# A change to a kernel

A Trainium2 kernel in raw Bass. Each change is traced through the code before it is run; then its result is given, and at the end why.

## The inputs

From the reference program:

~~~python
D_MODEL = 1024
BATCH = 1
SEQ = 256
DEPTH = 2
N_HEADS = 16
HEAD_DIM = D_MODEL // N_HEADS
N_KV_GROUPS = 4
HEADS_PER_GROUP = N_HEADS // N_KV_GROUPS
N_BRANCH = 3
CMP_LEN = 32
CMP_STRIDE = 16
CMP_HIDDEN = 4 * HEAD_DIM
SLC_LEN = 64
SLC_TOP_N = 16
WINDOW = 512
Q_BLOCK = 64
D_FF = 2816
CONV_WIDTH = 3
RMS_EPS = 1e-6
NEG_INF = -1e30
FORCE_SCORE = 1e30
GRID_W = 64
CTX_LEN = 256
N_MIXERS = 3
Q_BLOCK_2 = 128
ROPE_BASE = 10000.0
NORM_EPS = 1e-6
DIFF_DH = 64
DIFF_HEADS = D_MODEL // (2 * DIFF_DH)
GQA_DH = 128
GQA_HEADS = D_MODEL // GQA_DH
GQA_KV_HEADS = max(GQA_HEADS // 4, 1)
GQA_GROUP = GQA_HEADS // GQA_KV_HEADS
GLA_HEADS = 4
GLA_DK = D_MODEL // 2
GLA_DV = D_MODEL
GLA_DK_H = GLA_DK // GLA_HEADS
GLA_DV_H = GLA_DV // GLA_HEADS
GLA_GATE_RANK = 16
GLA_TAU = 16.0
GLA_CHUNK = 64
FFN_HIDDEN = ((8 * D_MODEL // 3 + 255) // 256) * 256
N_A = len(range(0, DEPTH, N_MIXERS))
N_B = len(range(1, DEPTH, N_MIXERS))
N_C = len(range(2, DEPTH, N_MIXERS))
def setup_inputs(seed=0):
    out = dict(first_inputs(seed))
    for name, value in second_inputs(seed + 1).items():
        if name != "x":
            out[name + "_2"] = value
    return out
def setup_inputs(seed=0):
    import zlib
    import numpy as np
    out = dict(_drawn_inputs(seed))
    spreads = {}
    factors = {'ada_b': 2.814,
     'kv_norm_g': 3.07,
     'kv_ada_b': 8.0,
     'cmp_pos': 3.199,
     'ada_b_2': 5.0,
     'norm1_g_2': 8.0,
     'norm2_g_2': 8.0,
     'diff_q_norm_2': 8.0,
     'diff_k_norm_2': 8.0,
     'diff_lambda_q1_2': 64.0,
     'diff_lambda_k1_2': 64.0,
     'diff_lambda_q2_2': 8.0,
     'diff_lambda_k2_2': 8.0,
     'diff_subln_2': 8.0,
     'gqa_q_norm_2': 8.0,
     'gqa_k_norm_2': 8.0}
    for name, (base, spread) in spreads.items():
        noise = np.random.default_rng([zlib.crc32(name.encode()), seed]).standard_normal(out[name].shape)
        drawn = base * np.exp(spread * noise) if base else spread * noise
        out[name] = jnp.asarray(drawn.astype(out[name].dtype))
    for name, factor in factors.items():
        out[name] = (out[name] * factor).astype(out[name].dtype)
    return out
~~~

## The kernel

This version passes the check below. Parts that the changes do not touch are left out, as marked.

~~~python
from contextlib import ExitStack, contextmanager
import concourse.bass as bass
import numpy as np
from concourse import mybir
F32 = mybir.dt.float32
F32R = mybir.dt.float32r
ALU = mybir.AluOpType
ACT = mybir.ActivationFunctionType
AX_X = mybir.AxisListType.X
P = 128
D = 1024
KC = D // P
# ... lines 13 to 24 left out
CMP_LEN, CMP_STRIDE = 32, 16
N_CMP = (SEQ - CMP_LEN) // CMP_STRIDE + 1
# ... lines 27 to 32 left out
VEC_UNITS = 4
# ... lines 34 to 36 left out
class Tally:
# ... lines 38 to 41 left out
    def done(self, ins, sem, label=None, by=1):
        ins.then_inc(sem, by)
        self.now[sem.name] = self.now.get(sem.name, 0) + by
        if label is not None:
            assert label not in self.marks, label
            self.marks[label] = self.now[sem.name]
    def at(self, label):
        return 1 if self.known is None else self.known[label]
def trace(nc, t, io, out, stop):
    ctx = ExitStack()
    with ctx:
        def sb(name, shape, dt=F32):
            return ctx.enter_context(nc.sbuf_tensor(name, shape, dt))
        def sem(name):
            return ctx.enter_context(nc.semaphore(name))
# ... lines 57 to 66 left out
        diag = sb("diag", [P, 2, 512])
        ident = sb("ident", [P, P])
        ones = sb("ones", [P, P])
        cols = sb("cols", [P, 512])
        modv = sb("modv", [P, 32, 16])
        modc = sb("modc", [P, 3, 16])
# ... lines 73 to 79 left out
        bank_all = ctx.enter_context(nc.psum_tensor("bank", [P, 8, 512], F32))
        bank = [bank_all[:, i, :] for i in range(8)]
        norm_s = sb("norm_s", [P, 8, 8])
        q_scale = sb("q_scale", [P, KC])
        w_landed = [sem(f"w_landed{i}") for i in range(RING)]
        ada_landed = [sem(f"ada_landed{i}") for i in range(ADA_RING)]
        hi_done = sem("hi_done")
        lo_done = sem("lo_done")
        w_used = sem("w_used")
        first_landed = [sem(f"first_landed{n}") for n in range(FIRST)]
        cmp_landed = sem("cmp_landed")
        ada_used = sem("ada_used")
        ada_rowed = sem("ada_rowed")
# ... lines 93 to 98 stand in the diff
        mhi_done = sem("mhi_done")
        mlo_done = sem("mlo_done")
        rows_landed = sem("rows_landed")
        cond_landed = sem("cond_landed")
        x_landed = sem("x_landed")
        late_landed = sem("late_landed")
        tables_landed = sem("tables_landed")
        lam_landed = sem("lam_landed")
        pe_s = sem("pe_s")
        dve_s = sem("dve_s")
        act_s = sem("act_s")
        pool_s = sem("pool_s")
        stored = sem("stored")
# ... lines 112 to 135 left out
        def rv(v):
            return v if v < CMP_AT else v + 1
        def made_by_dve(m):
            return [v for s in subs if s["dv"] for v in range(s["v"], s["v"] + s["nvec"]) if rv(v) < m]
        def rowed(m):
            return m + 1 - len(made_by_dve(m))
        def ring_free(n):
            m = n // VEC_UNITS
            v = m if m < CMP_AT else m - 1
# ... lines 145 to 150 stand in the diff
            return VECS.index(s["v0"] + j)
        def bias_col(p):
            v = VECS[p]
            if v < 9:
                return col_at["ada_b"] + v * KC
            if v < 11:
                return col_at["kv_ada_b"] + (v - 9) * KC
            if v < 20:
                return col_at["ada_b"] + (v - 2) * KC
# ... lines 160 to 173 left out
        def add(kind, w_in, w_out, T, nvec, v0, g_pre, g_post, weight, steps, parts, bsteps, Td=None):
            hb, slots = (2048, 0) if len(subs) in (4, 5, 6) else (0, 0 if (Td or T) == 512 else 2048)
            s = dict(n=len(subs), kind=kind, Td=Td or T, hb=hb, slots=slots, A=1 if len(subs) == 4 else 0, xb=0 if T == 256 and len(subs) not in (3, 4) else 4, cs=(1, 0) if kind == "diff" else (0, 1),
                     ks=[3, 4, 5, 6, 7, 0, 1, 2] if kind == "diff" else list(range(KC)), w_in=w_in, w_out=w_out, T=T, v=N["vec"], nvec=nvec, v0=v0, dv=len(subs) in (0, 1, 2, 4, 6, 8), u=N["unit"], c=N["chunk"],
                     b=N["bstep"], sc=N["silu"], sb=list(N["step"]), g_pre=g_pre, g_post=g_post, weight=weight,
                     post=g_post is not None, late=4 if nvec == 5 else 1 if kind == "conv" else None, units=steps * parts, bsteps=bsteps)
# ... lines 180 to 188 left out
        subs = []
# ... lines 190 to 201 left out
        subs = subs[:stop]
# ... lines 203 to 212 left out
        def for_b(eng, s, f):
            if s["bsteps"] == FC // 2 and not s["dv"]:
# ... lines 215 to 226 left out
        def has_vec(s, i):
            return s["dv"] or s["nvec"] == 3 or s["nvec"] == 1 and i is None
# ... lines 229 to 245 left out
        def after_kv(s):
            return s["n"] > 0 and subs[s["n"] - 1]["kind"] == "kv"
# ... lines 248 to 252 left out
        flat_diag = diag[:, :, :].rearrange("p h d -> p (h d)")
# ... lines 254 to 258 left out
        flat_astat = astat[:, :, :, :].rearrange("p b k r -> p (b k r)")
# ... lines 260 to 293 left out
        def d_max(J, m_=slice(0, 2)):
            return flat_astat[:, J % 4 * 8:J % 4 * 8 + 2][:, m_]
        def d_coef(J):
            return flat_astat[:, J % 4 * 8 + 2:J % 4 * 8 + 3]
        def d_inv(J):
            return flat_astat[:, J % 4 * 8 + 3:J % 4 * 8 + 4]
# ... lines 300 to 305 left out
        acc = [gate_b[:, 1, :], gate_b[:, 0, :]]
        def streams(vi):
            return 2 if subs[8]["v"] <= vi < subs[8]["v"] + subs[8]["nvec"] else 1
        NEG_LAM = stat[:, 30:31]
        SUBLN = stat[:, 27:28]
        def gate_bank(s, h, c=0):
            if s["kind"] == "diff":
                return bank[2 * c + h]
            return bank[h if s["kind"] in ("nsa", "gqa") else 4 + h if s["kind"] == "conv" else 6 + h]
# ... lines 315 to 343 left out
        def xt_pair(c, k):
            z = (4 + 4 * c + k // 4) % 8
            return bank_all[:, z:z + 3:2, k % 4 * P:(k % 4 + 1) * P]
# ... lines 347 to 349 left out
        def st(kind, tt, j):
# ... lines 351 to 368 left out
        at = [KEEP]
# ... lines 370 to 398 left out
        probs = [a.rearrange("p (r s) -> p r s", r=R) for a in
                 (gate_b[:, 0, :], gate_b[:, 1, :], diag[:, :, :].rearrange("p h d -> p (h d)"),
# ... lines 401 to 422 left out
        def load_rows(eng, some, landed_):
            n = 0
            for at, rows, flat in some:
                done = 0
                while done < rows:
# ... lines 428 to 430 left out
                    eng.dma_start(diag[r:r + k, 0, c:c + P], flat[done:done + k, :]).then_inc(landed_, 16)
# ... lines 432 to 435 left out
        def _(sp):
            def load_unit(u, src, k, i=None, per=0, n=None):
# ... lines 438 to 441 left out
                sp.dma_start(dst, src).then_inc(w_landed[s], 16)
            def load_vec(v, src, j, half, i=None):
                for q in (2 * half, 2 * half + 1):
                    n = rv(v) * VEC_UNITS + q
# ... lines 446 to 455 left out
                    a = src[q * 2 * P:(q + 1) * 2 * P, bass.ds(c0, D)].rearrange("(k p) n -> p k n", p=P)
# ... lines 457 to 463 left out
            for n in range(FIRST):
                src, j = ada_src(n // VEC_UNITS)
                q = n % VEC_UNITS
                a = src[q * 2 * P:(q + 1) * 2 * P, j * D:(j + 1) * D].rearrange("(k p) n -> p k n", p=P)
# ... lines 468 to 472 left out
            def load_cmp(prev, s):
# ... lines 474 to 476 left out
                sp.wait_ge(pe_s, t.at((f"s{prev['n']}", "gate", 0, 1)))
                sp.wait_ge(ada_sum, rv(prev["v"] + prev["nvec"] - 1) + 1)
                sp.wait_ge(act_s, t.at((f"s{s['n']}", "xss", 1, 1)))
                for q in range(2):
                    for kv in range(2):
                        for dst, c, sem_ in cmp_places(q, kv):
                            src = io["cmp_w1"][kv][q * D + c.start * P:q * D + c.stop * P, :].rearrange("(c p) h -> p c h", p=P)
                            sp.dma_start(dst.rearrange("p (c h) -> p c h", h=256), src).then_inc(sem_, 16)
            def load_tables(s):
                w = Wide(s)
                prev = subs[s["n"] - 1]
                sp.wait_ge(pe_s, t.at((f"s{prev['n']}", "gate", prev["Td"] // 256 - 1, 1)))
# ... lines 489 to 491 left out
                for k in range(2):
                    src = io[w.norms[k]][0].partition_broadcast(P).unsqueeze(1).broadcast_to([P, w.hh, w.dh])
                    sp.dma_start(flat_diag[:, 512 + k * 256:768 + k * 256].rearrange("p (h d) -> p h d", d=w.dh),
                                 src).then_inc(tables_landed, 16)
# ... lines 496 to 509 left out
            for s in subs:
                u = s["u"]
                if s["kind"] == "ffn":
                    first = ada_src(s["v"])
                    later = ada_src(s["v"] + 1) if s["nvec"] > 1 else (None, 0)
                    def block3(k0, i):
                        for k in range(3):
# ... lines 517 to 522 left out
                            k_vec = (1, 2) if after_kv(s) and i is None else (0, 2) if s["dv"] else (0, 1)
                            if k in k_vec and has_vec(s, i):
                                src, j0 = first if i is None else (later[0], later[1] - 1)
                                load_vec(s["v"], src, j0, k_vec.index(k), i)
# ... lines 527 to 565 left out
        def _(pool):
            g = nc.gpsimd
            g.memset(ones[:, :], 1.0)
            t.done(g.memset(cond[:, :, :, :], 0.0), pool_s, "ones")
            t.done(g.memset(ident[:, :], 0.0), pool_s, "id0")
            pool.wait_ge(pool_s, t.at("id0"))
            t.done(g.affine_select(out=ident[:, :], in_=ident[:, :], compare_op=ALU.not_equal, fill=1.0, base=0,
                                   pattern=[[-1, P]], channel_multiplier=1), pool_s, "ident")
# ... lines 574 to 611 left out
            def nsa_pool(tag):
                for J, (g_, tt, br, nk) in enumerate(nsa_jobs):
                    pool.wait_ge(dve_s, t.at((tag, "coef", J)))
                    pr = nsa_probs(J)[:, :, 0:nk]
                    cf = n_stat(J, 4).unsqueeze(2).broadcast_to([P, R, nk])
# ... lines 617 to 630 left out
        def _(act):
# ... lines 632 to 663 left out
            def y_stats(s, tt):
                tag = f"s{s['n']}"
                if not s["post"]:
                    return
                for h in range(2):
# ... lines 669 to 671 left out
                    t.done(a.activation(junk(h), y_bank(s["Td"], tt, h)[:, :], ACT.Square, accum_out=st(0, tt, h)),
# ... lines 673 to 675 left out
                t.done(a.activation(st(0, tt, 3), st(0, tt, 1), ACT.Sqrt, scale=1.0 / D, bias=st(0, tt, 2)), act_s, (tag, "root", tt))
            def x_norm(prev, s, tt):
# ... lines 678 to 687 left out
                for h in range(2):
                    if mark is not None:
                        act.wait_ge(dve_s, t.at((mark[0], "x", tt, h)))
                    t.done(a.activation(junk(h), xs[:, tt, h * 512:(h + 1) * 512], ACT.Square, accum_out=st(1, tt, h)),
# ... lines 692 to 694 left out
                t.done(a.activation(st(1, tt, 3), st(1, tt, 1), ACT.Sqrt, scale=1.0 / D, bias=st(1, tt, 2)), act_s, (tag, "xroot", tt))
# ... lines 696 to 698 left out
                t.done(a.activation(xn(tt)[:, 512:1024], xs[:, tt, 512:1024], ACT.Copy, scale=st(1, tt, 4)), act_s, (tag, "xnb", tt))
            def affine(s, k):
                tag = f"s{s['n']}"
                act.wait_ge(pe_s, t.at((tag, "tr", 0, k // 4)))
                t.done(a.activation(h32(s, k, 0), xt(s, 0, k), ACT.Identity, scale=modc[:, s["A"], k:k + 1],
                                    bias=modv[:, mv(s, 0), k:k + 1]), act_s, (tag, "h32", k, 0))
# ... lines 705 to 765 left out
            def table(func):
# ... lines 767 to 770 left out
                else:
                    act.wait_ge(pool_s, t.at("ident"))
                t.done(a.activation(stat[:, 26:27], ident[:, 0:1], func), act_s, ("table", n))
            def gate(s, tag, c):
                for h in range(2):
                    act.wait_ge(pe_s, t.at((tag, "gate", c, h)))
                    t.done(a.copy(gate_b[:, c, h * 512:(h + 1) * 512], gate_bank(s, h, c)[:, :]), act_s, (tag, "gateb", c, h))
            def kv_act(s, tag):
                u = s["u"]
                for n in range(6):
# ... lines 781 to 784 left out
                    if n in (2, 4):
                        for q in range(2):
                            act.wait_ge(*unit_part(s, tag, n, q))
                            for src in range(2):
                                for dst in range(2):
                                    ins = a.copy(kT[64 * dst:64 * dst + 64, n // 2 - 1, 2 * q + src, :],
                                                 bank[2 * (n % 2) + q][64 * src:64 * src + 64, 0:256])
# ... lines 792 to 795 left out
            def cmp_act(j):
# ... lines 797 to 802 left out
                else:
# ... lines 804 to 806 left out
                    t.done(a.mul(vc[0:N_CMP, :], bank[4][0:N_CMP, 0:GROUPS * DH], 0.5), act_s, "cmp_kept")
# ... lines 808 to 848 left out
            def wide_act(s, tag):
# ... lines 850 to 853 left out
                for n in range(s["units"] + 1):
                    if n < s["units"]:
# ... lines 856 to 870 left out
                        if n < w.nk:
# ... lines 872 to 877 left out
                            t.done(a.activation(flat_astat[:, 32:32 + k], flat_astat[:, 16:16 + k], ACT.Sqrt), act_s, (tag, "rroot", n))
                    i = n - 1
                    if 0 <= i < w.nk:
                        act.wait_ge(pe_s, t.at((tag, "ut", i)))
                        for c in range(2):
                            k = w.tiles(i) * P
                            if w.diff and i == 0 and c == 0:
                                act.wait_ge(*ring_free(rv(s["v"] - 1) * VEC_UNITS + 3))
# ... lines 886 to 891 left out
            def diff_act(s, tag, w):
                jobs = diff_jobs
                for J in range(len(jobs) + 4):
# ... lines 895 to 911 left out
                    if J == len(jobs) + 2:
                        gate(s, tag, 0)
# ... lines 914 to 923 left out
                gate(s, tag, 1)
# ... lines 925 to 952 left out
            act.wait_ge(pool_s, t.at("ones"))
# ... lines 954 to 958 left out
            for si, s in enumerate(subs):
# ... lines 960 to 966 left out
                if s["kind"] == "ffn":
                    def step(j, i=None):
# ... lines 969 to 980 left out
                        if after_kv(s) and i is None and j < 3:
# ... lines 982 to 999 left out
                if s["kind"] in ("ffn", "conv"):
                    for k in range(s["Td"] // 256):
                        gate(s, tag, k)
                    if T == 512:
                        mid_split(s, 0)
                def turn_over(j, i):
# ... lines 1006 to 1009 left out
                    if j == 0 and i is None and s["kind"] in ("nsa", "gqa"):
                        gate(s, tag, 0)
# ... lines 1012 to 1018 left out
        def _(dve):
# ... lines 1020 to 1034 left out
            def vec_row(vi, i=None, z=4):
                dve.wait_ge(ada_used, ring_free(rv(vi) * VEC_UNITS + 3)[1] + (0 if i is None else i * VEC_UNITS))
                v.tensor_copy(ada_row[:, :], bank[z][:, :]).then_inc(ada_rowed, 1)
            def vec_col(vi, i=None, z=5, o=0):
                dve.wait_ge(ada_sum, rv(vi) + 1 + (0 if i is None else i))
                src = bank[z][:, o:o + 16].rearrange("p (c s h) -> p s h c", c=4, s=2)
                for st in range(2):
                    if i is None:
                        dst, b = modv[:, vi, 8 * st:8 * st + 8], cols[:, bias_col(vi):bias_col(vi) + 8]
                    else:
                        flat = modv[:, :, :].rearrange("p v c -> p (v c)")
                        dst = flat[:, bass.ds(i * 16 + (vi * 16 + 8 * st), 8)]
                        b = cols[:, bass.ds(i * 8 + bias_col(vi), 8)]
                    ins = v.tensor_tensor(dst.rearrange("p (h c) -> p h c", h=2), src[:, st], b.rearrange("p (h c) -> p h c", h=2), ALU.add)
                ins.then_inc(ada_col, 1)
            def acc_ops(vi, ks, i=None):
                b = 0 if VECS[vi] < 20 else 1
                for kk in ks:
                    q, k = kk // 2, kk % 2
                    n = rv(vi) * VEC_UNITS + q
# ... lines 1055 to 1057 left out
                    if kk == 0:
                        dve.wait_ge(ada_sum, rv(vi) + (0 if i is None else i))
                    else:
                        dve.wait_ge(acc_s, acc_base(vi) + kk + (0 if i is None else i * 8))
                    for c in range(streams(vi)):
                        if kk == 0:
                            ins = v.tensor_scalar(acc[c], w, cond[:, b, kk, c:c + 1], None, ALU.mult)
                        else:
                            ins = v.scalar_tensor_tensor(out=acc[c], in0=w, scalar=cond[:, b, kk, c:c + 1], in1=acc[c], op0=ALU.mult, op1=ALU.add)
# ... lines 1067 to 1074 stand in the diff
                        dst = modv[:, :, :].rearrange("p v c -> p (v c)")[:, bass.ds(i * 16 + ((vi - 1) * 16 + 8 * c), 8)]
                        per = bias_col(vi + 1) - bias_col(vi)
                        b = cols[:, bass.ds(i * per + (bias_col(vi) - per), 8)]
                    ins = v.tensor_tensor(dst, src, b, ALU.add)
                ins.then_inc(ada_col, 1)
            def mod_in(s, tag):
                dve.wait_ge(ada_col, max(rv(mv(s, 0)), rv(mv(s, 1))) + 1)
                for st in range(s["T"] // 256):
                    g = cols[:, s["g_pre"]:s["g_pre"] + 8]
                    t.done(v.scalar_tensor_tensor(out=modc[:, s["A"], 8 * st:8 * st + 8], in0=modv[:, mv(s, 1), 8 * st:8 * st + 8],
                                                  scalar=1.0, in1=g, op0=ALU.add, op1=ALU.mult), dve_s, (tag, "A", st))
            def mean(kind, tt, src, mark):
                dve.wait_ge(act_s, t.at(src))
                t.done(v.tensor_scalar(st(kind, tt, 2), st(kind, tt, 0), 1.0 / D, EPS, ALU.mult, ALU.add), dve_s, mark)
            def inverse(kind, tt, src, mark):
                dve.wait_ge(act_s, t.at(src))
                t.done(v.reciprocal(st(kind, tt, 4), st(kind, tt, 3)), dve_s, mark)
# ... lines 1092 to 1097 left out
            def y_update(s, tt):
                tag, T = f"s{s['n']}", s["Td"]
                dve.wait_ge(act_s, t.at((tag, "gateb", T // 256 - 1, 1)))
                for h in range(2):
                    if tt == 1 and h == 0 and early_upd(s):
                        if s["post"]:
                            mean(0, tt, (tag, "ss", tt, 0), (tag, "mean0", tt))
                        continue
                    if s["post"]:
# ... lines 1107 to 1113 left out
                    if s["post"] and h == 0:
                        mean(0, tt, (tag, "ss", tt, 0), (tag, "mean0", tt))
                if s["post"]:
                    inverse(0, tt, (tag, "root", tt), (tag, "yrstd", tt))
                for h in range(2):
                    x = xs[:, tt, h * 512:(h + 1) * 512]
                    dve.wait_ge(dve_s, t.at((tag, "upd", tt, h)))
                    if s["post"]:
                        t.done(v.scalar_tensor_tensor(out=x, in0=upd(h), scalar=st(0, tt, 4), in1=x, op0=ALU.mult, op1=ALU.add),
# ... lines 1123 to 1125 left out
            def x_norm(s, tt, meanwhile=()):
# ... lines 1127 to 1133 left out
                t.done(v.tensor_scalar(xn(tt)[:, 0:512], xs[:, tt, 0:512], st(1, tt, 4), None, ALU.mult), dve_s, (tag, "xn", tt))
                if tight(s):
                    t.done(v.tensor_scalar(xn(tt)[:, 512:1024], xs[:, tt, 512:1024], st(1, tt, 4), None, ALU.mult), dve_s, (tag, "xnb", tt))
# ... lines 1137 to 1140 left out
            def affine(s, k, tt, src_tag):
# ... lines 1142 to 1149 left out
                t.done(v.tensor_scalar(h32(s, k, tt), xt(s, tt, k), modc[:, s["A"], k:k + 1], modv[:, mv(s, 0), k:k + 1], ALU.mult, ALU.add),
                       dve_s, (tag, "h32", k, tt))
            def affine_pair(s, k, c):
# ... lines 1153 to 1157 left out
                t.done(v.tensor_scalar(h32_pair(k), xt_pair(c, k), modc[:, s["A"], 8 * c + k:8 * c + k + 1],
                                       modv[:, mv(s, 0), 8 * c + k:8 * c + k + 1], ALU.mult, ALU.add), dve_s, (tag, "h32", k, c))
# ... lines 1160 to 1202 left out
                    if second_pairs(s):
                        for k in s["ks"]:
                            lo_pair(s, k, s["cs"][1])
                    split(nu + 1)
            def gate(s, tag, st):
                if st == 0:
                    dve.wait_ge(ada_col, rv(mv(s, 2)) + 1)
                gv = modv[:, mv(s, 2), 8 * st:8 * st + 8]
# ... lines 1211 to 1224 stand in the diff
                    split(u + n + AHEAD)
                    if n in (0, 2) and s["n"] + 1 < len(subs):
                        for k in range(KC):
                            affine(subs[s["n"] + 1], k, n // 2, tag)
                    if n < 2:
                        for q in range(2):
                            dve.wait_ge(*unit_part(s, tag, n, q))
                            for src in range(2):
                                b = bank[2 * (n % 2) + q][64 * src:64 * src + 64, 0:256]
                                v.tensor_copy(kc2[0:64, n, 2 * q + src, 0:256], b)
                                ins = v.tensor_copy(kc2[64:128, n, 2 * q + src, 0:255], b[:, 1:256])
                            t.done(ins, dve_s, (tag, "ev", n, q))
                    if n in (3, 4):
                        kv = n - 3
                        dve.wait_ge(dve_s, t.at((tag, "ev", kv, 1)))
                        for c in range(16):
                            src = kc2[:, kv, :, 2 * c:2 * c + CMP_STRIDE * (N_CMP - 1) + 1:CMP_STRIDE]
                            col = col_at["cmp_pos"] + kv * 16 + c
                            ins = v.tensor_scalar(blk[:, kv, c, :].rearrange("p (g n) -> p g n", g=GROUPS), src,
# ... lines 1244 to 1254 left out
            def cmp_gelu_end():
                dve.wait_ge(act_s, t.at("cmp_tanh"))
                v.scalar_tensor_tensor(out=hg, in0=hx2, scalar=1.0, in1=hx, op0=ALU.add, op1=ALU.mult).then_inc(ada_col, 1)
            def nsa_dve(s, tag):
# ... lines 1259 to 1271 left out
                for J in range(len(jobs) + 3):
                    if J < len(jobs):
# ... lines 1274 to 1283 left out
                        if br == 0:
                            dve.wait_ge(dve_s, t.at((tag, "least", J, R - 1)))
                            least = n_stat(J, 0).unsqueeze(2).broadcast_to([P, R, nk])
# ... lines 1287 to 1294 left out
                    if 0 <= J - 1 < len(jobs):
# ... lines 1296 to 1299 left out
                        if br == 0:
                            t.done(v.reduce_sum(den, nsa_probs(i)[:, :, 0:nk], AX_X), dve_s, (tag, "den", i))
# ... lines 1302 to 1317 left out
            def wide_dve(s, tag):
# ... lines 1319 to 1322 left out
                if w.diff:
# ... lines 1324 to 1326 left out
                    t.done(v.reduce_sum(stat[:, 28:30], lam_in[:, 0:4:2, :], AX_X), dve_s, (tag, "lsum"))
# ... lines 1328 to 1336 left out
                def make_tables(k):
                    cg, sg, gain = w.tables(4 * k)
                    for tt in range(2):
                        cos = flat_diag[:, tt * dh:(tt + 1) * dh].unsqueeze(1).broadcast_to([P, hh, dh])
                        ins = v.tensor_tensor(cg[:, tt * 256:(tt + 1) * 256].rearrange("p (h d) -> p h d", h=hh), cos,
                                              gain.rearrange("p (h d) -> p h d", h=hh), ALU.mult)
                        for a_ in range(2):
                            for part in range(2):
                                o = a_ * 2 * q4 + part * q4
                                out_ = sg[:, tt * 256:(tt + 1) * 256].rearrange("p (h d) -> p h d", h=hh)[:, :, o:o + q4]
                                sin = flat_diag[:, 256 + tt * dh + o:256 + tt * dh + o + q4].unsqueeze(1).broadcast_to([P, hh, q4])
                                g0 = a_ * 2 * q4 + (1 - part) * q4
                                gg = gain[:, g0:g0 + q4].unsqueeze(1).broadcast_to([P, hh, q4])
# ... lines 1350 to 1352 left out
                for n in range(s["units"]):
                    split(u + n + AHEAD)
                    if n < w.nk:
# ... lines 1356 to 1360 left out
                        t.done(v.reduce_sum(flat_astat[:, 0:k], w.sq[:, 0:nt * WCOL].rearrange("p (n d) -> p n d", d=dh), AX_X), dve_s, (tag, "rsum", n))
                        dve.wait_ge(dve_s, t.at((tag, "rsum", n)))
                        t.done(v.tensor_scalar(flat_astat[:, 16:16 + k], flat_astat[:, 0:k], 1.0 / dh, EPS, ALU.mult, ALU.add), dve_s, (tag, "rmean", n))
                        dve.wait_ge(act_s, t.at((tag, "rroot", n)))
                        t.done(v.reciprocal(flat_astat[:, 48:48 + k], flat_astat[:, 32:32 + k]), dve_s, (tag, "rinv", n))
                        dve.wait_ge(dve_s, t.at((tag, "rinv", n)))
                        rs = flat_astat[:, 48:48 + k].unsqueeze(2).broadcast_to([P, k, dh])
# ... lines 1368 to 1370 left out
                        if nt == 4:
                            c3 = nat[:, 512:1024].rearrange("p (t c) -> p t c", t=2)
                            v.tensor_tensor(c3, c3, gain.unsqueeze(1).broadcast_to([P, 2, WCOL]), ALU.mult)
# ... lines 1374 to 1386 left out
            def diff_dve(s, tag, w):
                jobs = diff_jobs
                def osum(h):
                    dve.wait_ge(act_s, t.at((tag, "osq", h)))
                    t.done(v.reduce_sum(ada_row[:, 4 * h:4 * h + 4], silu_t[:, h % 2, :].rearrange("p (t d) -> p t d", t=4), AX_X), dve_s, (tag, "osum", h))
                for J in range(len(jobs) + 1):
                    if J < len(jobs):
# ... lines 1394 to 1398 left out
                        t.done(v.reduce_max(d_max(J), bank_all[:, 2 * b:2 * b + 2, 0:nk], AX_X, negate=True), dve_s, (tag, "neg", J))
                    if J == len(jobs):
                        gate(s, tag, 0)
# ... lines 1402 to 1413 left out
                gate(s, tag, 1)
# ... lines 1415 to 1423 left out
                for h in range(8):
                    o = w.qT[:, h, :].rearrange("p (t d) -> p t d", t=4)
                    rs = ada_row[:, 96 + 4 * h:100 + 4 * h].unsqueeze(2).broadcast_to([P, 4, P])
                    t.done(v.tensor_tensor(o, o, rs, ALU.mult), dve_s, (tag, "on", h))
            def gqa_dve(s, tag, w):
                jobs = gqa_jobs
                for J in range(len(jobs) + 1):
                    if J < len(jobs):
                        b = J % 2
                        dve.wait_ge(pe_s, t.at((tag, "s", J)))
                        t.done(v.reduce_max(astat[:, b, 0, 0:1], bank[b][:, :], AX_X), dve_s, (tag, "max", J))
# ... lines 1435 to 1455 left out
            for si, s in enumerate(subs):
                tag = f"s{si}"
                if s["A"] == 0:
# ... lines 1459 to 1463 left out
                    if si and subs[si - 1]["late"]:
                        acc_col(subs[si - 1]["v"] + subs[si - 1]["late"], pause_bank(s))
                u, c, T = s["u"], s["c"], s["T"]
                if s["kind"] == "ffn":
                    def step(j, i=None):
                        split(u + 2 * j + 2, i, 6)
                        split(u + 2 * j + 3, i, 6)
                        if j == 10 and T == 512:
                            gate(s, tag, 1)
# ... lines 1473 to 1477 left out
                            else:
                                dve.wait_ge(w_used, u + 2 * j + 2 + k)
                            o = (2 * j + q) * T if i is None else i * (6 * T) + (2 * j + q) * T
                            v.tensor_tensor(mid[:, bass.ds(o, T)], silu_t[:, q, 0:T], bank[2 + q][:, 0:T], ALU.mult).then_inc(mid_done, 1)
                    def block3(j0, i):
                        for j in range(3):
                            step(j, i)
                            if after_kv(s) and i is None and j == 0:
# ... lines 1486 to 1492 stand in the diff
                                    cmp_gelu_end()
                            elif j == 1 and has_vec(s, i):
                                vec_row(s["v"], i)
                        if has_vec(s, i) and not s["dv"]:
                            vec_col(s["v"], i)
                    for_steps(dve, s, block3)
                    for j in (9, 10):
                        if j == 10:
                            gate(s, tag, 0)
                            if T == 256:
# ... lines 1503 to 1509 stand in the diff
                    w0 = col_at["a_conv"]
# ... lines 1511 to 1517 stand in the diff
                            mid_split(s, 0)
                        for q in range(2):
                            n = c + 2 * j + q
                            k = 2 * j + q
                            cs, vp = silu_t[:, q, 0:256], conv_t[:, q, 0:258]
                            y1, y2 = silu_t[:, q, 256:512], silu_t[:, q, 0:256]
                            L = lambda x: (tag, x, k)
                            if k >= 2:
# ... lines 1526 to 1549 left out
                        if j == 2:
                            gate(s, tag, 0)
# ... lines 1552 to 1561 left out
                def turn_over(j, i):
# ... lines 1563 to 1566 left out
                    if j == 0 and i is None and s["kind"] in ("nsa", "gqa"):
                        gate(s, tag, 0)
# ... lines 1569 to 1572 left out
                    if s["nvec"] == 5:
                        if j < 2:
                            acc_ops(s["v"] + 3, (6 + j,))
                        if j == 3:
                            acc_col(s["v"] + 3, 2)
# ... lines 1578 to 1584 left out
        def _(pe):
            m = nc.tensor
            def vec_acc(vi, half, i=None, z0=4, qs=None):
                b = 0 if VECS[vi] < 20 else 1
                for q in qs or (2 * half, 2 * half + 1):
                    n = rv(vi) * VEC_UNITS + q
                    s = n % ADA_RING
                    if n < FIRST and i is None:
                        src = ada_first[n]
                        pe.wait_ge(first_landed[n], 16)
                    else:
                        src = ada[:, s, :]
                        pe.wait_ge(ada_landed[s], landed(n) + (0 if i is None else i * (16 * VEC_UNITS // ADA_RING)))
                    for k in range(2):
                        for h in range(2):
                            z = 32 * (2 * k + h)
                            ins = m.matmul(bank[z0][z:z + 32, :], cond[:, b, 2 * q + k, :],
                                           src[:, k * D + h * 512:k * D + (h + 1) * 512],
                                           start=(q == 0), stop=(q == VEC_UNITS - 1), tile_position=(0, z))
                    ins.then_inc(ada_used, 1)
            def vec_sum(vi, i=None, z=5, o=0):
                k = 0 if i is None else i
                if vi or i is not None:
                    pe.wait_ge(ada_col, rv(vi) + k)
                pe.wait_ge(ada_rowed, rowed(rv(vi)) + k)
                for c in range(4):
                    ins = m.matmul(bank[z][:, o + 4 * c:o + 4 * c + 4], ada_row[:, c * P:(c + 1) * P], sel[:, :], start=True, stop=True)
                ins.then_inc(ada_sum, 1)
            def acc_sum(vi, z, i=None):
                pe.wait_ge(acc_s, acc_base(vi) + (8 if i is None else i * 8))
# ... lines 1615 to 1622 stand in the diff
                if first and T == 512:
                    tag = f"s{s['n']}"
                    pe.wait_ge(dve_s, t.at((tag, "h32", ks[3], s["cs"][1])))
                    for part in range(2):
                        for k in ks:
                            h0 = s["hb"] + k * T
                            wh = w_hi[:, slot, k * WCOL + q * P:k * WCOL + (q + 1) * P]
                            wl = w_lo[:, slot, k * WCOL + q * P:k * WCOL + (q + 1) * P]
                            if part == 0:
# ... lines 1632 to 1662 left out
                    m.matmul(dst[:, 0:T], wh, h_hi[:, h0:h0 + T], start=(k == ks[0]), stop=False)
                    m.matmul(dst[:, 0:T], wh, h_lo[:, h0:h0 + T], start=False, stop=False)
                    ins = m.matmul(dst[:, 0:T], wl, h_hi[:, h0:h0 + T], start=False, stop=(k == ks[-1]))
                return ins
            def turn(s, tt):
                tag = f"s{s['n']}"
                for h in range(2):
                    pe.wait_ge(*((dve_s if tight(s) else act_s, t.at((tag, "xnb", tt))) if h else (dve_s, t.at((tag, "xn", tt)))))
                    for k in range(4 * h, 4 * h + 4):
# ... lines 1672 to 1682 stand in the diff
                nb = s["bsteps"]
                o = s["slots"]
                u = s["u"] + s["units"]
                pe.wait_ge(ada_col, rv(s["v"] + (0 if s["kind"] == "conv" else 2 if s["dv"] else s["nvec"] - 1)) + 1)
                if s["kind"] in ("ffn", "conv"):
                    pe.wait_ge(act_s, t.at((tag, "gateb", T // 256 - 1, 1)))
                if T == 512 and s["kind"] == "ffn":
                    pe.wait_ge(mid_done, s["c"] + 2 * s["bsteps"])
                def ready(j, i=None):
# ... lines 1692 to 1723 left out
                if s["kind"] in ("nsa", "gqa"):
                    gate(s, tag, 0)
# ... lines 1726 to 1728 left out
                if s["dv"]:
                    for j in range(2, nb - 2):
                        step(j, None)
                        if j == 2 and s["nvec"] == 5:
                            pe.wait_ge(mid_done, s["c"] + 2 * nb)
                            acc_sum(s["v"] + 3, 2)
# ... lines 1735 to 1779 left out
            def kv_pe(s, tag):
                u, T = s["u"], s["T"]
                for n in range(6):
                    pe.wait_ge(lo_done, u + n + 1)
                    if n == 1:
                        pe.wait_ge(ada_col, rv(subs[s["n"] - 1]["v"] + 4) + 1)
# ... lines 1786 to 1802 left out
            def cmp_first(tag):
# ... lines 1804 to 1815 left out
                m.matmul(bank[6][0:64, 0:64], ones[:, 0:64], ones[:, 0:64], start=True, stop=True).then_inc(ada_sum, 1)
            def cmp_turn():
                pe.wait_ge(ada_col, CMP_AT + 1)
                for hc in range(2):
                    ins = m.transpose(bank[5][:, hc * P:(hc + 1) * P], hg[:, hc * P:(hc + 1) * P], ident[:, :])
# ... lines 1821 to 1833 left out
            def nsa_pe(s, tag):
# ... lines 1835 to 1853 left out
                def free_slot(n):
                    if n >= 2:
                        what, i, kt = nsa_slots[n - 2]
                        if what == "v":
                            pe.wait_ge(ada_col, rv(s["v"] + i) + 1)
                        else:
                            pe.wait_ge(dve_s if kt else act_s, t.at((tag, "evac", n - 2)))
                for J in range(len(jobs) + 4):
# ... lines 1862 to 1875 left out
                    if 0 <= J - 3 < len(jobs):
# ... lines 1877 to 1879 left out
                        for kt in range((nk + P - 1) // P):
# ... lines 1881 to 1883 left out
                            for r in range(R):
                                ins = m.transpose(bank[4 + n % 2][0:w, turned_at(r):turned_at(r) + P], nsa_probs(i)[:, r, kt * P:kt * P + w], ident[:, :])
# ... lines 1886 to 1890 left out
                    if J in nsa_vec:
                        vi, q = s["v"] + nsa_vec[J][0], nsa_vec[J][1]
                        if q == 0 and vi > s["v"]:
                            pe.wait_ge(ada_rowed, rowed(rv(vi - 1)))
# ... lines 1895 to 1913 left out
            def wide_pe(s, tag):
                w, u = Wide(s), s["u"]
                for n in range(s["units"] + 1):
# ... lines 1917 to 1935 left out
                    if 0 <= i < w.nk:
# ... lines 1937 to 1939 left out
                        for c in range(2):
                            for tt in range(w.tiles(i)):
                                o = tt * WCOL + c * P
                                ins = m.transpose(bank[4 + c][:, tt * P:(tt + 1) * P], w.nat(i)[:, o:o + P], ident[:, :])
# ... lines 1944 to 1950 left out
                for J in range(len(jobs) + lag + 1):
# ... lines 1952 to 1964 left out
                    if 0 <= J - lag < len(jobs):
                        i = J - lag
                        h, tt, k0 = jobs[i]
                        src, dst = (probs_d[(i + 2) % 4][0], bank[4 + i % 2]) if w.diff else (probs_g[i % 2], bank[2 + i % 2])
# ... lines 1969 to 1971 left out
                        for kt in range(4 - k0):
                            ins = m.transpose(dst[:, kt * P:(kt + 1) * P], src[:, kt * P:(kt + 1) * P], ident[:, :])
                        t.done(ins, pe_s, (tag, "jt", i))
                    if w.diff and J == len(jobs) + 2:
                        pe.wait_ge(act_s, t.at((tag, "exp", len(jobs) - 1)))
                        gate(s, tag, 0)
# ... lines 1978 to 1992 left out
                if w.diff:
                    gate(s, tag, 1)
                    for h in range(8):
# ... lines 1996 to 2000 left out
                        for tt in range(4):
                            ins = m.transpose(bank[h % 4][:, tt * P:(tt + 1) * P], w.qT[:, h, tt * P:(tt + 1) * P], ident[:, :])
# ... lines 2003 to 2007 left out
            pe.wait_ge(pool_s, t.at("ident"))
            n_c = pieces[3][0]
            t.done(m.transpose(bank[7][:, 0:n_c], diag[0:n_c, 0, 0:P], ident[0:n_c, 0:n_c]), pe_s, "cond_t")
# ... lines 2011 to 2015 left out
            for b in range((ncol + P - 1) // P):
                rows = min(P, ncol - b * P)
                ins = m.transpose(bank[6][:, b * P:b * P + rows], diag[0:rows, 0, b * P:(b + 1) * P], ident[0:rows, 0:rows])
# ... lines 2019 to 2024 left out
            def fills(s):
                return s is not None and s["n"] > 0 and s["nvec"] > 0 and s["xb"] == 0 and s["kind"] != "nsa" and not s["dv"]
            for si, s in enumerate(subs):
                tag = f"s{si}"
                u, c, T = s["u"], s["c"], s["T"]
                def up_step(j, i, parts, banks, first, also=None):
                    k = 0 if i is None else i * 3
                    for part in range(parts):
                        n = u + parts * j + part
                        pe.wait_ge(lo_done, n + 1 + k * parts)
                        for q in range(2):
                            if s["kind"] == "ffn":
                                if part == 0 and (s["sc"] + 2 * j + q >= 2 or i is not None):
                                    pe.wait_ge(silu_done, s["sc"] + 2 * j + q - 1 + 2 * k)
                                if part == 1 and (c + 2 * j + q >= 2 or i is not None):
                                    pe.wait_ge(mid_done, c + 2 * j + q - 1 + 2 * k)
                            elif j:
                                if part < 2:
                                    pe.wait_ge(dve_s, t.at((tag, "v", 2 * (j - 1) + q)))
                                else:
                                    pe.wait_ge(mid_done, c + 2 * (j - 1) + q + 1)
                            ins = cols_product(s, bank[banks[part] + q], n % RING, q, first and part == 0 and q == 0)
                            ins.then_inc(w_used if q else part_done[part], 1)
                            if also:
                                for f in also.get((part, q), ()):
                                    f()
                if s["kind"] == "ffn":
                    def block3(j0, i):
                        for j in range(3):
                            first = i is None and j == 0
                            if j < 2 and has_vec(s, i) and not first and not s["dv"]:
                                vec_acc(s["v"], j, i)
                            also = None
                            if after_kv(s) and i is None:
                                kv_tag = f"s{s['n'] - 1}"
# ... lines 2060 to 2066 stand in the diff
                        if has_vec(s, i) and not s["dv"]:
# ... lines 2068 to 2074 stand in the diff
                        also[0, 1] = (lambda: gate(s, tag, 0),)
                        also[1, 0] = (lambda: gate(s, tag, 1),)
                    up_step(10, None, 2, (0, 2), False, also)
                elif s["kind"] == "conv":
                    v0 = s["v"]
                    def early_gate():
                        pe.wait_ge(ada_col, rv(v0) + 1)
# ... lines 2082 to 2088 stand in the diff
                    continue
                elif s["kind"] == "nsa":
                    nsa_pe(s, tag)
                elif s["kind"] in ("diff", "gqa"):
                    wide_pe(s, tag)
                nxt = subs[si + 1] if si + 1 < len(subs) else None
                n_tiles = s["Td"] // P
                def after(tt):
                    if nxt and n_tiles == 4 and tt >= 2:
                        turn(nxt, tt - 2)
                down(s, tag, after, nxt)
                if nxt:
                    turn(nxt, n_tiles - 2)
                    if s["late"]:
                        acc_sum(s["v"] + s["late"], pause_bank(nxt))
# ... lines 2104 to 2121 left out
def program(nc, shapes, marks):
    io = {n: nc.dram_tensor(f"in_{n}", shapes[n], F32, kind="ExternalInput").ap() for n in NAMES + ["rope64", "rope128"]}
# ... lines 2124 to 2137 left out
~~~

## The check

Each version is built for the chip and then run in the instruction-level simulator with its race detector on. The run must end, and the outputs must be finite and agree with the reference within bounds. A version can fail by a data race, a semaphore race, a deadlock, NaN or inf, wrong values, a read of memory that it has not written, or a refusal by the build. The simulator fills memory that was never written with NaN and refuses most reads of bytes that still belong to an earlier tile.

## Change 1, to the kernel above

~~~diff
--- before.py
+++ after.py
@@ -93,6 +93,7 @@
         ada_sum = sem("ada_sum")
         ada_col = sem("ada_col")
         acc_s = sem("acc_s")
+        acc_red = sem("acc_red")
         part_done = [sem(f"part_done{i}") for i in range(3)]
         silu_done = sem("silu_done")
         mid_done = sem("mid_done")
@@ -145,6 +146,11 @@
             if m != CMP_AT and v in made_by_dve(m + 1):
                 return acc_s, 8 * len(made_by_dve(m)) + 2 * (n % VEC_UNITS) + 2
             return ada_used, n + 1 - VEC_UNITS * len(made_by_dve(m))
+        def reduced(v):
+            late = [s["v"] + s["late"] for s in subs if s["late"]]
+            return len([x for x in made_by_dve(rv(v) + 1) if x not in late])
+        def is_late(v):
+            return v in [s["v"] + s["late"] for s in subs if s["late"]]
         def acc_base(v):
             return 8 * len(made_by_dve(rv(v)))
         def mv(s, j):
@@ -1067,8 +1073,16 @@
                     ins.then_inc(acc_s, 1)
             def acc_col(vi, z, i=None):
                 dve.wait_ge(ada_sum, rv(vi) + (1 if i is None else i))
+                if not is_late(vi):
+                    for c in range(streams(vi)):
+                        src = bank_all[:, z + 2 * c:z + 2 * c + 2, :].rearrange("p b (k q) -> p (b k) q", q=P)
+                        ins = v.reduce_sum(flat_astat[:, 8 * c:8 * c + 8], src, AX_X)
+                    ins.then_inc(acc_red, 1)
+                    dve.wait_ge(acc_red, reduced(vi) + (0 if i is None else i - 1))
                 for c in range(streams(vi)):
-                    src = bank[z][:, 32 * c:32 * c + 32].rearrange("p (c j) -> p c j", j=4)[:, :, 0]
+                    src = flat_astat[:, 8 * c:8 * c + 8]
+                    if is_late(vi):
+                        src = bank[z][:, 32 * c:32 * c + 32].rearrange("p (c j) -> p c j", j=4)[:, :, 0]
                     if i is None:
                         dst, b = modv[:, vi, 8 * c:8 * c + 8], cols[:, bias_col(vi):bias_col(vi) + 8]
                     else:
@@ -1211,14 +1225,6 @@
                 if s["post"]:
                     t.done(v.scalar_tensor_tensor(out=modc[:, 2, 8 * st:8 * st + 8], in0=gv, scalar=s["weight"],
                                                   in1=cols[:, s["g_post"]:s["g_post"] + 8], op0=ALU.mult, op1=ALU.mult), dve_s, (tag, "G", st))
-                    gv = modc[:, 2, 8 * st:8 * st + 8]
-                    dve.wait_ge(dve_s, t.at((tag, "G", st)))
-                for h in range(2):
-                    if st:
-                        dve.wait_ge(pe_s, t.at((tag, "gate", st - 1, h)))
-                    for k in range(4):
-                        ins = v.tensor_scalar(diag[:, h, k * P:(k + 1) * P], ident[:, :], gv[:, 4 * h + k:4 * h + k + 1], None, ALU.mult)
-                    t.done(ins, dve_s, (tag, "diag", st, h))
             def kv_dve(s, tag):
                 u = s["u"]
                 for n in range(6):
@@ -1486,7 +1492,7 @@
                                 cmp_gelu()
                             if s["dv"]:
                                 if j == 0 and i is not None:
-                                    acc_col(s["v"], 5, i)
+                                    acc_col(s["v"], 4, i)
                                 if j < 2:
                                     acc_ops(s["v"], range(4 * j, 4 * j + 4), i)
                                 if after_kv(s) and i is None and j == 0:
@@ -1503,7 +1509,7 @@
                                 mid_split(s, 0)
                         step(j)
                         if s["dv"] and j == 9:
-                            acc_col(s["v"] + 2, 5)
+                            acc_col(s["v"] + 2, 4)
                         if s["nvec"] == 5:
                             acc_ops(s["v"] + 3, range(0, 4) if j == 9 else range(4, 6))
                 elif s["kind"] == "conv":
@@ -1511,7 +1517,7 @@
                     for j in range(4):
                         split(u + 3 * j + 2)
                         if j == 3:
-                            acc_col(s["v"], 5)
+                            acc_col(s["v"], 4)
                         split(u + 3 * j + 3)
                         split(u + 3 * j + 4)
                         if j == 3:
@@ -1615,8 +1621,11 @@
                 pe.wait_ge(ada_col, rv(vi) + (0 if i is None else i - 1))
                 for st in range(streams(vi)):
                     for c in range(KC):
-                        o = 32 * st + 4 * c
-                        ins = m.matmul(bank[z][:, o:o + 4], acc[st][:, c * P:(c + 1) * P], ones[:, 0:4], start=True, stop=True)
+                        if is_late(vi):
+                            o = 32 * st + 4 * c
+                            ins = m.matmul(bank[z][:, o:o + 4], acc[st][:, c * P:(c + 1) * P], ones[:, 0:4], start=True, stop=True)
+                        else:
+                            ins = m.transpose(bank[z + 2 * st + c // 4][:, c % 4 * P:(c % 4 + 1) * P], acc[st][:, c * P:(c + 1) * P], ident[:, :])
                 ins.then_inc(ada_sum, 1)
             def cols_product(s, dst, slot, q, first=False):
                 T, ks = s["T"], s["ks"]
@@ -1672,11 +1681,18 @@
                         ins = m.transpose(xt(s, tt, k), xn(tt)[:, k * P:(k + 1) * P], ident[:, :])
                     t.done(ins, pe_s, (tag, "tr", tt, h))
             def gate(s, tag, c):
+                if s["post"]:
+                    gv = modc[:, 2, 8 * c:8 * c + 8]
+                    pe.wait_ge(dve_s, t.at((tag, "G", c)))
+                else:
+                    gv = modv[:, mv(s, 2), 8 * c:8 * c + 8]
+                    pe.wait_ge(ada_col, max(rv(mv(s, 2)), rv(s["v"] + 2) if s["dv"] else 0) + 1)
                 for h in range(2):
                     if c:
                         pe.wait_ge(act_s, t.at((tag, "gateb", c - 1, h)))
-                    pe.wait_ge(dve_s, t.at((tag, "diag", c, h)))
-                    t.done(m.matmul(gate_bank(s, h, c)[:, :], ones[:, :], diag[:, h, :], start=True, stop=True), pe_s, (tag, "gate", c, h))
+                    for k in range(4):
+                        ins = m.transpose(gate_bank(s, h, c)[:, k * P:(k + 1) * P], gv[:, 4 * h + k:4 * h + k + 1].broadcast_to([P, P]), ident[:, :])
+                    t.done(ins, pe_s, (tag, "gate", c, h))
             def down(s, tag, after, after_s):
                 T = s["Td"]
                 n_tiles = T // P
@@ -2060,7 +2076,7 @@
                                 also = ({(0, 1): (lambda: pe.wait_ge(act_s, t.at((kv_tag, "ev", 5, 0))),)},
                                         {(1, 1): (cmp_turn,)}, {(1, 0): (cmp_second,)})[j]
                             elif s["dv"] and j == 0 and i is not None:
-                                also = {(0, 1): (lambda: acc_sum(s["v"], 5, i),)}
+                                also = {(0, 1): (lambda: pe.wait_ge(act_s, t.at("cmp_kept")) if after_kv(s) else None, lambda: acc_sum(s["v"], 4, i))}
                             elif first and s["nvec"] and not fills(s) and not s["dv"]:
                                 also = {(0, 0): (lambda: vec_acc(s["v"], 0),)}
                             up_step(j, i, 2, (0, 2), first, also)
@@ -2068,7 +2084,7 @@
                             vec_sum(s["v"], i)
                     for_steps(pe, s, block3)
                     also = {}
-                    up_step(9, None, 2, (0, 2), False, {(0, 1): (lambda: acc_sum(s["v"] + 2, 5),)} if s["dv"] else None)
+                    up_step(9, None, 2, (0, 2), False, {(0, 1): (lambda: acc_sum(s["v"] + 2, 4),)} if s["dv"] else None)
                     if T == 256:
                         also[1, 0] = (lambda: gate(s, tag, 0),)
                     else:
@@ -2082,7 +2098,7 @@
                         gate(s, tag, 0)
                     up_step(0, None, 3, (0, 2, 6), True)
                     up_step(1, None, 3, (0, 2, 6), False)
-                    up_step(2, None, 3, (0, 2, 6), False, {(1, 1): (lambda: acc_sum(v0, 5),)})
+                    up_step(2, None, 3, (0, 2, 6), False, {(1, 1): (lambda: acc_sum(v0, 4),)})
                     up_step(3, None, 3, (0, 2, 6), False, {(2, 0): (early_gate,)})
                 elif s["kind"] == "kv":
                     kv_pe(s, tag)
~~~

### Trace

**Step 1. The hunks in order.**
- New semaphore `acc_red`.
- New `reduced(v)` and `is_late(v)`, which count and classify DVE-made vectors.
- `acc_col`: non-late vectors get a `reduce_sum` of two PSUM banks per stream into `flat_astat[:, 8c:8c+8]`, an `acc_red` increment and wait, then the bias add.
- DVE `gate`: the `diag` writes, the `G` self-wait and the wait on PE's previous gate are gone.
- Three DVE `acc_col` calls move from bank 5 to 4.
- `acc_sum`: eight ones-matmuls become eight transposes over banks `z+2*st` and the next; late vectors keep the old form.
- PE `gate`: waits on `G` or `ada_col`, then transposes a broadcast column of `modc`/`modv`.
- PE calls move to bank 4; one adds a wait on `cmp_kept`.

**Step 2. Arithmetic of the new sum.** For c = 0, `acc[0][:, 0:128]` is transposed into bank 4, columns 0..127. For c = 5 it goes to bank 5, columns 128..255. The source `"p b (k q) -> p (b k) q"` has steps 512 for b and 128 for k, so they merge into eight groups. Group c, summed over q, is output column c for each partition, matching the old `[:, :, 0]`. Stream 1 uses banks 6 and 7 on both sides (`z + 2 * c` and `z + 2 * st`). Values and shapes agree. One transpose writes 512 bytes, inside one bank. The reduction has one PSUM input and an SBUF output, legal on VectorE.

**Step 3. Is `ident` ready and fp32 transpose legal?** PE waits `pool_s` for `"ident"` at its start. Existing transposes already move fp32 into these PSUM tensors. PSUM data overwritten by a transpose needs no earlier bit state.

**Step 4. The `acc_red` counts.** Suppose a dv sub has v = 0 and nvec 3. At i = 1, vector 0 is collected: `reduced(0)+0` = 1, after one increment. At i = 2: 1+1 = 2, two increments. At j = 9, `reduced(2)` = 3, three increments. For the nvec 5 sub, v+3 is not late and counts; v+4 is late and is excluded by both `reduced` and `acc_col`. A conv has v late-free and v+1 late, again matching. All increments and waits are on DVE, so no foreign increment can satisfy a wait. With two streams only the last reduction increments; both reductions are on the strict-FIFO Vector queue, and the wait follows them, which also satisfies the Trainium skill's warning in "VectorE: DVE Perf Modes" that a same-engine read-after-write needs a semaphore.

**Step 5. Banks 4 and 5 in an ffn.** Up products use banks 0..3 (`(0, 2)` plus q), ffn gates use 6 and 7. The first `acc_sum` is at i = 1, after the first block consumed the transposed x. Reuse at the next vector waits `ada_col, rv(vi)+i-1`, reached after the previous `acc_col` has read. In the after-kv sub ACT reads `bank[4][0:N_CMP, ...]` at `"cmp_kept"`. Could PE overwrite it? The new first lambda waits on exactly that label before `acc_sum`. The conditional lambda parses as intended, and the comma makes a tuple. ACT reaches that mark within the first block's j < 3, before any i = 1 work, so no cycle arises.

**Step 6. Bank 3 for v+3.** `acc_sum(s["v"] + 3, 2)` now also writes bank 3. It follows `pe.wait_ge(mid_done, s["c"] + 2 * nb)`; the last mid increment is for q = 1, which reads `bank[3]`, so both banks are drained. The output banks of `y_bank` are left out; the printed `mid_done` wait before `down` exists only for T = 512, which indicates that T = 256 outputs avoid banks 0..3. The following kv products take banks 2 and 3 at n = 1, after `ada_col, rv(...+4)+1`, later than this collection.

**Step 7. Conv.** Its parts use 0..3, 6 and 7. Its gate banks are 4 and 5, the same as the new sum. `early_gate` waits `ada_col, rv(v0)+1`, raised by `acc_col`, so the DVE reads are over. `streams(vi)` is 2 only for the vectors of `subs[8]`, and conv is not that sub, so a second stream into 6 and 7 does not arise.

**Step 8. Two streams, sub 8.** `acc_sum(v+2, 4)` at step 9 writes 4..7, and the gate at step 10 writes 6 and 7. If there is no post norm, `max(..., rv(s["v"] + 2) if s["dv"])` waits until DVE has read them. If there is one, `G` is issued in DVE order after `acc_col`. PE reaches that gate after it issued the sum, and DVE collects at j = 9, before anything at j = 10, so this ends.

**Step 9. Can that `max` hang a conv?** A dv conv has only v and late v+1 around its gate, so a wait on v+2 would never be met if conv lacked a post norm. The call that sets `g_post` is left out. `scalar=s["weight"]` is applied only when post, and the first model's vectors come in nines, as three weighted sublayers; conv among them being post is consistent. This remains a risk, not a finding.

**Step 10. The gate's value.** Input element [p, j] is `gv[p]`; transposed, out[j, p] = `gv[p]`, a row repeated on every partition. The old product of ones and a diagonal gave the same. A zero step in the free dimension is an ordinary step; dim 0 still steps one row.

**Step 11. Orders lost with `diag`.** PE formerly waited for a DVE mark late in the stream. With post, `G` sits at the same place. Without post only `ada_col` remains, so gate banks need other cover. Diff: `pe.wait_ge(act_s, t.at((tag, "exp", len(jobs) - 1)))` precedes gate 0, and an exponential follows the DVE maximum. Its c = 1 uses banks 2 and 3, also score banks, thus covered. Gqa: gate follows transposes of the last probabilities, which depend on those maxima; the exact waits are left out. For T = 512 ffn, gate 1 reuses 6 and 7 after `"gateb", c-1, h`.

**Step 12. Write after read on `modc[:, 2]`.** Could DVE rewrite it for the next sub while PE reads? `y_update` waits for the last `gateb`, which follows PE's gate; the next sub's `G` comes after. The two c halves are disjoint columns. `load_tables` writes `diag` after PE's previous gate, and fewer accesses to `diag` remain.

**Step 13. `flat_astat[:, 0:16]`.** Other printed uses are in the attention subs, whose consumers finish before the following update. Late collections do not use it. The previous bias add raises `ada_col`, PE's `acc_sum` waits for that before it raises `ada_sum`, and the next reduction waits for `ada_sum`, so the two are ordered.

**Step 14. Weighing.** No printed line gives a certain fault. The riskiest new access is the sum into bank 4 after the compression, closed by the wait on `"cmp_kept"`; next come the two-stream gate banks, closed by the `max` wait. Remaining doubts are the unseen conv norm and the unseen gqa waits. The forecast is a pass.

Verdict before the run: it passes the check (chance of passing: 77 in 100).

### Result

The version passed the check. It also gave the right result on a Trainium2 chip.

## Why change 1 passed

A near version failed with a data race:

~~~text
PsumBankConflict: PSUM bank conflict (core 0): PE WRITE(bank) and the earlier DVE READ(bank) both use PSUM bank 6, partitions 0-31, and nothing orders them: the earlier instruction is DVE instruction #1610 and engine PE is only synchronized with DVE instructions through #1605.
Prior Instruction I-7947 : DVE TensorReduce out=[dt.float32@astat_set+8:[[64, 128], [1, 8]]] in=[dt.float32@bank_set+3072:[[4096, 128], [128, 8], [1, 128]]] op=AluOpType.add axis=AxisListType.X  update:S[acc_red]++1
[cut]
~~~

From that version to this one:

~~~diff
--- before.py
+++ after.py
@@ -1687,5 +1687,5 @@
                 else:
                     gv = modv[:, mv(s, 2), 8 * c:8 * c + 8]
-                    pe.wait_ge(ada_col, rv(mv(s, 2)) + 1)
+                    pe.wait_ge(ada_col, max(rv(mv(s, 2)), rv(s["v"] + 2) if s["dv"] else 0) + 1)
                 for h in range(2):
                     if c:
~~~

The easiest place to break is the gate of the two-stream sub. `streams(vi)` is 2 for the vectors of `subs[8]`, so `acc_sum(s["v"] + 2, 4)` transposes into banks 4 to 7, and DVE reads banks 6 and 7 in the second reduction of `acc_col`. That sub's ffn gate then writes `6 + h`.

Before the change, PE waited for the `diag` mark, which DVE set in its own gate at j = 10, after `acc_col` at j = 9. With `diag` removed and no post norm, only the `ada_col` wait remains. In the near version it counted only `mv(s, 2)`, the gate's own vector, which can be ready before `s["v"] + 2` has been reduced.

The message shows this. A DVE TensorReduce reads at offset 3072 = 6 × 512, bank 6. It writes astat+8, the second stream, and increments `acc_red`. It is instruction #1610, while PE is ordered only through #1605. The message does not name the PE instruction, which is likely the gate's first transpose.

The `max(...)` makes PE wait for the `ada_col` increment of `s["v"] + 2`. DVE raises that after its `acc_red` wait, so both reads are done. The rule, from the message and from the Trainium skill's page "PSUM — Partial Sum Buffer", is that two engines on one bank and partition group must be ordered.

The trace in hindsight. The forecast was right. Step 8 decided it: it placed the sum in banks 4 to 7, the gate in 6 and 7, and closed the overlap with the `max` wait. Steps 6, 7, 9 and 11 leaned on left-out lines: the output banks for T = 256, the conv's place among the subs, the conv's post norm and the gqa waits. The pass settles step 9's doubt about a conv hang, since the run ended, and shows no conflict from the others in the simulator. It does not prove those unseen lines for the chip; the chip run shows only a right result.

To carry over. When a change removes a buffer whose semaphore wait stood before a PSUM write, and also widens another use of PSUM, check that the wait left behind covers the last read of every bank now shared, including those of the second stream.
